# A change to a kernel

A Trainium2 kernel in Tile. Each change is traced through the code before it is run; then its result is given, and at the end why.

## The inputs

From the reference program:

~~~python
D_MODEL = 1024
BATCH = 1
SEQ = 512
DEPTH = 2
GRID_W = 64
CTX_LEN = 256
ATTN_HEADS = 4
ATTN_HEAD_DIM = 64
ATTN_V_DIM = 2 * ATTN_HEAD_DIM
ATTN_WIDTH = ATTN_HEADS * ATTN_V_DIM
QK_WIDTH = ATTN_HEADS * 2 * ATTN_HEAD_DIM
POOL_WINDOWS = (2, 4, 8, 16)
POOL_WIDTH = D_MODEL // 4
POOL_GROUP = POOL_WIDTH // len(POOL_WINDOWS)
CONV_WIDTH = D_MODEL // 4
CONV_KERNEL = 31
CONV_PAD = CONV_KERNEL // 2
MIX_WIDTH = ATTN_WIDTH + POOL_WIDTH + CONV_WIDTH
IN_WIDTH = 2 * QK_WIDTH + ATTN_WIDTH + POOL_WIDTH + 2 * CONV_WIDTH
SPLITS = (QK_WIDTH, 2 * QK_WIDTH, 2 * QK_WIDTH + ATTN_WIDTH,
          2 * QK_WIDTH + ATTN_WIDTH + POOL_WIDTH,
          2 * QK_WIDTH + ATTN_WIDTH + POOL_WIDTH + CONV_WIDTH)
FFN_HIDDEN = ((8 * D_MODEL + 3 * 256 - 1) // (3 * 256)) * 256
ROPE_THETA = 10000.0
EPS = 1e-6
BLOCK_Q = 128
DEPTH_2 = 1
V_HEAD_DIM = 128
QK_NOPE_DIM = 128
QK_ROPE_DIM = 64
Q_LORA_RANK = 256
KV_LORA_RANK = 256
MLA_HEADS = D_MODEL // (2 * V_HEAD_DIM)
def setup_inputs(seed=0):
    out = dict(first_inputs(seed))
    for name, value in second_inputs(seed + 1).items():
        if name != "x":
            out[name + "_2"] = value
    return out
def setup_inputs(seed=0):
    import zlib
    import numpy as np
    out = dict(_drawn_inputs(seed))
    spreads = {}
    factors = {'b_mod': 3.061,
     'norm1_g': 8.0,
     'q_norm_g': 8.0,
     'k_norm_g': 8.0,
     'lambda_q1': 6.71,
     'lambda_k1': 8.0,
     'lambda_q2': 27.064,
     'lambda_k2': 2.846,
     'subln_g': 46.277,
     'pool_scale': 8.0,
     'conv_dw_b': 64.0,
     'conv_ln_g': 64.0,
     'conv_ln_b': 64.0,
     'norm2_g': 6.446,
     'ctx_2': 6.376,
     'c_ctx_2': 2.701,
     'b_mod_2': 2.929,
     'g_norm_mix_2': 4.187,
     'g_norm_ffn_2': 16.298,
     'g_q_norm_2': 24.841,
     'w_uq_2': 3.503,
     'g_kv_norm_2': 24.499,
     'lb_fwd_2': 8.0,
     'lb_bwd_2': 8.0,
     'g_hgrn_norm_2': 44.445}
    for name, (base, spread) in spreads.items():
        noise = np.random.default_rng([zlib.crc32(name.encode()), seed]).standard_normal(out[name].shape)
        drawn = base * np.exp(spread * noise) if base else spread * noise
        out[name] = __import__('jax').numpy.asarray(drawn.astype(out[name].dtype))
    for name, factor in factors.items():
        out[name] = (out[name] * factor).astype(out[name].dtype)
    return out
~~~

## The kernel

This version passes the check below. Parts that the changes do not touch are left out, as marked.

~~~python
import math
from contextlib import ExitStack
import numpy as np
import concourse.bass as bass
import concourse.tile as tile
from concourse import mybir
from concourse._compat import with_exitstack
F32 = mybir.dt.float32
F32R = mybir.dt.float32r
I32 = mybir.dt.int32
AF = mybir.ActivationFunctionType
ALU = mybir.AluOpType
AX = mybir.AxisListType
PSUM = bass.MemoryType.PSUM
D = 1024
NX = 512
NCX = 256
NT = NX + NCX
KD = D // 128
FF = 2816
NJ = FF // 128
EPS = 1e-6
WINDOWS = (2, 4, 8, 16)
TAPS = 31
PAD = TAPS // 2
CONV_VECTOR_TAPS = 6
CTX = slice(0, NCX)
LAT = slice(NCX, NT)
def _cols(v):
    return np.ascontiguousarray(np.asarray(v, np.float32).reshape(-1, 128).T)
def _ktile(w):
    k, n = w.shape
    return np.ascontiguousarray(w.reshape(k // 128, 128, n).transpose(1, 0, 2)).reshape(128, -1)
PV_ITEMS = [
# ... lines 35 to 43 left out
PV_OFF = {}
# ... lines 45 to 48 left out
PV_N = _o
def _axial():
    theta = np.float32(10000.0)
    half = 32
    inv = theta ** (-np.arange(0, half, 2, dtype=np.float32) / np.float32(half))
    row = np.repeat(np.arange(8), 64).astype(np.float32)
    col = np.tile(np.arange(64), 8).astype(np.float32)
    ang = np.concatenate([row[:, None] * inv, col[:, None] * inv], axis=-1)
    return np.cos(ang), np.sin(ang)
def _shape_constants():
# ... lines 59 to 76 left out
    L = 256
# ... lines 78 to 98 left out
    o["c2T"] = _ktile(a["ctx_2"][0].T)
# ... lines 100 to 165 left out
        for j0, jn, cn in DOWN[l]:
# ... lines 167 to 170 left out
DOWN = [
# ... lines 172 to 175 left out
class Weights:
    def __init__(self, k, specs, ahead=1):
        self.k, self.specs, self.ahead = k, specs, ahead
        self.done, self.used, self.q = 0, 0, []
    def _load(self, spec):
# ... lines 181 to 184 left out
        if kind == "mod":
            raws = []
            for s in halves:
                raw = k.p_raw.tile([128, hn], F32, tag="raw", name="raw")
# ... lines 189 to 192 left out
        hi = p.tile([128, n], F32R, tag="whi", name="whi")
        lo = p.tile([128, n], F32R, tag="wlo", name="wlo")
        for s in halves:
            raw = k.p_raw.tile([128, hn], F32, tag="raw", name="raw")
# ... lines 197 to 200 left out
    def next(self, key):
        while self.done < min(len(self.specs), self.used + 1 + self.ahead):
            self.q.append(self._load(self.specs[self.done][1:]))
            self.done += 1
        assert self.specs[self.used][0] == key, (self.specs[self.used][0], key)
        self.used += 1
        return self.q.pop(0)
class K:
    def __init__(self, tc, ins, out, ctx, dbg=None, stop=None):
        self.tc, self.nc, self.I, self.out, self.ctx = tc, tc.nc, ins, out, ctx
        self.dbg, self.stop = dbg, stop
        self.pending = []
    def mm3(self, ps, lh, ll, rh, rl, start, stop, after=None):
        mm = self.nc.tensor.matmul
        i = mm(ps, lhsT=lh, rhs=rh, start=start, stop=False)
        if after is not None:
            self.order(i, after)
        mm(ps, lhsT=lh, rhs=rl, start=False, stop=False)
        return mm(ps, lhsT=ll, rhs=rh, start=False, stop=stop)
    def order(self, ins, after):
        self.tc.add_manual_dep(
            ins.ins, after.ins.name,
            mybir.DependencyInfo(mybir.DependencyClass.NoSync, mybir.DependencyReason.DATA), reason="bank")
    def pv(self, name, i=None, n=1):
        o, w = PV_OFF[name]
        if i is None:
            return self.PV[:, o:o + w]
        return self.PV[:, o + i:o + i + n]
    def ps(self, shape, tag="pj"):
        return self.p_ps.tile(shape, F32, tag=tag, name=tag, bufs=2)
    def any_ps(self, shape, tags=("pj", "ap")):
        self.bank = (getattr(self, "bank", 0) + 1) % len(tags)
        return self.ps(shape, tags[self.bank])
    def s2(self, shape, name="s2t"):
        return self.p_ps.tile(shape, F32, tag="s2", name=name, bufs=2)
    def tmp(self, tag, shape):
        return self.p_tmp.tile(shape, F32, tag=tag, name=tag, bufs={"nm": 2, "sq": 2, "ev": 2}.get(tag, 1))
    def small(self, shape, name="smallt"):
        return self.p_small.tile(shape, F32, tag="small", name=name)
    def rsqrt(self, src, scale, n, tag="rs"):
        nc = self.nc
        v, y, t = [self.p_small.tile([128, 8], F32, tag=tag + c, name=tag + c, bufs=4)[:, 0:n] for c in "vyt"]
        nc.vector.tensor_scalar(out=v, in0=src, scalar1=scale, scalar2=EPS, op0=ALU.mult, op1=ALU.add)
        nc.vector.tensor_scalar(out=t.bitcast(I32), in0=v.bitcast(I32), scalar1=1, scalar2=None, op0=ALU.logical_shift_right)
        nc.vector.tensor_scalar(out=y.bitcast(I32), in0=t.bitcast(I32), scalar1=-1.0, scalar2=float(0x5F3759DF), op0=ALU.mult, op1=ALU.add)
        for _ in range(3):
            nc.vector.scalar_tensor_tensor(out=t, in0=y, scalar=-0.5, in1=y, op0=ALU.mult, op1=ALU.mult)
            nc.vector.tensor_tensor(out=t, in0=t, in1=v, op=ALU.mult)
            nc.vector.scalar_tensor_tensor(out=y, in0=t, scalar=1.5, in1=y, op0=ALU.add, op1=ALU.mult)
        return y
    def colsum(self, ps, chunks):
        nc = self.nc
        last = None
        for t in range(ps.shape[1]):
            for i, c in enumerate(chunks):
                j = nc.tensor.matmul(ps[:, t, :], lhsT=c[:, t * 128:t * 128 + 128], rhs=self.ones, start=i == 0, stop=i == len(chunks) - 1)
                if last is not None and i == 0:
                    self.order(j, last)
                last = j
    def rstd_rows(self, chunks, n, scale, r=None, tag="ap"):
        nt = n // 128
        ps = self.ps([128, nt, 128], tag)
        self.colsum(ps, chunks)
        y = self.rsqrt(ps[:, :, 0], scale, nt)
        if r is None:
            r = self.ps([128, n], tag)
        for t in range(nt):
            self.nc.tensor.transpose(r[:, t * 128:t * 128 + 128], y[:, t:t + 1].to_broadcast([128, 128]), self.ident)
        return r
    def split(self, hi, lo, src, lo_eng=None):
        self.nc.scalar.copy(out=hi, in_=src)
        (lo_eng or self.nc.vector).tensor_tensor(out=lo, in0=src, in1=hi.bitcast(F32), op=ALU.subtract)
    def cond(self, l, a, b):
        nc = self.nc
        t = self.cond_t[l]
        nc.vector.memset(t, 0.0)
        for i, n in enumerate((a, b)):
            nc.scalar.activation(out=t[:, :, i], in_=self.pv(n), func=AF.Silu)
    def mod_slot(self, l, s):
        nc = self.nc
        raw = [r.rearrange("p (k n) -> p k n", k=4) for r in self.WM.next(("mod", l, s))]
        ps = self.ps([128, 256])
        for k in range(KD):
            g = 32 * (k % 4)
            nc.tensor.matmul(ps[g:g + 32], lhsT=self.cond_t[l][:, k, :], rhs=raw[k // 4][:, k % 4, :],
                             start=k < 4, stop=k >= 4, tile_position=(0, g))
        ev = self.tmp("ev", [128, 256])
        def post():
            nc.scalar.copy(out=ev, in_=ps)
        def post2():
            pt = self.ps([128, 2, 128])
            for i in range(2):
                nc.tensor.transpose(pt[:, i, :], ev[:, i * 128:i * 128 + 128], self.ident)
            m = self.MOD[l][:, 2 * s:2 * s + 2, :]
            nc.vector.tensor_reduce(out=m, in_=pt.rearrange("p c (j r) -> p c r j", j=4)[:, :, 0:2, :], axis=AX.X, op=ALU.add)
            bc = lambda ap: ap.unsqueeze(2).to_broadcast([128, 2, 2])
            nc.vector.tensor_tensor(out=m, in0=m, in1=bc(self.pv(f"b_mod{l}", 2 * s, 2)), op=ALU.add)
            q = s // 4
            if q in (1, 4):
                g = bc(self.pv(f"n{1 if q == 1 else 2}g{l}", 2 * (s % 4), 2))
                nc.vector.scalar_tensor_tensor(out=m, in0=m, scalar=1.0, in1=g, op0=ALU.add, op1=ALU.mult)
        return post, post2
    def modcol(self, l, q, k, ci):
        return self.MOD[l][:, 8 * q + k, ci:ci + 1]
    def new_h(self, seg):
        n = NX if seg == "x" else NCX
        p = self.p_hx if seg == "x" else self.p_hc
        return [(p.tile([128, n], F32R, tag="h" + seg + "h", name="hh"), p.tile([128, n], F32R, tag="h" + seg + "l", name="hl"))
                for _ in range(KD)]
    def sumsq(self, chunks, n):
        nc = self.nc
        acc = self.tmp("rt", [128, n])
        for i, x in enumerate(chunks):
            sq = self.tmp("sq", [128, n]) if i else acc
            nc.scalar.activation(out=sq, in_=x, func=AF.Square)
            if i:
                nc.vector.tensor_tensor(out=acc, in0=sq, in1=acc, op=ALU.add)
        return acc
    def norm_mod(self, l, which, x, ci, dst, cols=slice(None)):
        acc = self.sumsq([x[:, k, :] for k in range(KD)], x.shape[2])
        r = self.rstd_rows([acc], x.shape[2], 1.0 / D)
        for k in range(KD):
            self.norm_apply(l, which, x, ci, dst, cols, k, r)
    def norm_apply(self, l, which, x, ci, dst, cols, k, r, pool=False):
        nc = self.nc
        qs, qa = (0, 1) if which == 1 else (3, 4)
# ... lines 327 to 334 left out
        else:
            nc.vector.scalar_tensor_tensor(out=lo, in0=t, scalar=sh, in1=hi.bitcast(F32), op0=ALU.add, op1=ALU.subtract)
    def first_norm(self, xc, xt):
        nc = self.nc
        r = self.s2([128, 1024])
        segs = [(xc, 1, self.hc, slice(None), slice(0, NCX))]
        segs += [(xt[:, :, 256 * i:256 * i + 256], 0, self.hx, slice(256 * i, 256 * i + 256), slice(512 * i + 256, 512 * i + 512)) for i in range(2)]
        for x, _, _, _, rc in segs:
# ... lines 343 to 357 left out
    def halves(self, h):
        return [[(a[:, c], b[:, c]) for a, b in h] for c in (slice(0, 256), slice(256, 512))]
    def proj_fm(self, w, co, parts, kn=KD):
        hi, lo = w
        for k in range(kn):
            for ps, h in parts:
                self.mm3(ps, hi[:, k, co:co + 128], lo[:, k, co:co + 128], h[k][0], h[k][1], k == 0, k == kn - 1)
    def proj_tm(self, w, ps, h, tok, co, n, kn=KD):
        hi, lo = w
        last = None
        for i in range(ps.shape[1]):
            t = slice(tok + i * 128, tok + i * 128 + 128)
            prev = last
            for k in range(kn):
                last = self.mm3(ps[:, i, :], h[k][0][:, t], h[k][1][:, t], hi[:, k, co:co + n], lo[:, k, co:co + n],
                                k == 0, k == kn - 1, after=prev if k == 0 else None)
    def proj_tm_group(self, w, ps, hx, hc, g, co=0, n=256, kn=KD):
        self.proj_tm(w, ps, hc if g == 0 else hx, 0 if g == 0 else (g - 1) * 256, co, n, kn)
    def wv(self, key, kn=KD):
        hi, lo = self.W.next(key)
        return hi.rearrange("p (k n) -> p k n", k=kn), lo.rearrange("p (k n) -> p k n", k=kn)
    def dump(self, name, ap):
        if self.dbg is not None and name in self.dbg:
            self.nc.sync.dma_start(out=self.dbg[name], in_=ap)
    def lam(self, l):
# ... lines 383 to 388 left out
        sm = self.p_small.tile([128, 2], F32, tag="lams", name="lams", bufs=1)
# ... lines 390 to 394 left out
    def qk_tables(self, pa, l):
# ... lines 396 to 399 left out
        g4 = pa.tile([128, 2, 64], F32, tag="g4", name="g4")
        nc.sync.dma_start(out=g4, in_=self.I["rb"][l:l + 1, 256:384].rearrange("o (a d) -> o a d", a=2).to_broadcast([128, 2, 64]))
        nc.vector.tensor_scalar(out=g4[:, 0, :], in0=g4[:, 0, :], scalar1=0.125, scalar2=None, op0=ALU.mult)
        cg = pa.tile([128, 4, 2, 64], F32, tag="cg", name="cg")
        sg = pa.tile([128, 4, 2, 64], F32, tag="sg", name="sg")
# ... lines 405 to 411 left out
    def fm_item(self, w, ct, seg, dst):
        h, c, n = seg
        p = self.ps([128, n])
        self.proj_fm(w, ct * 128, [(p, h)])
        return lambda: dst(ct, c, n, p)
    def segs(self, l, hx, hc):
        return ([(hc, 0, NCX)] if l == 0 else []) + [(h, NCX + 256 * i, 256) for i, h in enumerate(self.halves(hx))]
    def conv_dst(self, pa, l):
# ... lines 420 to 424 left out
        def gate(ct, c, n, p):
            if ct not in sb:
                sb[ct] = pa.tile([128, NT], F32, tag=f"e{ct}", name="sb", bufs=2)
            nc.scalar.activation(out=sb[ct][:, c - off:c - off + n], in_=p, func=AF.Tanh, scale=0.5)
        def value(ct, c, n, p):
            o = PAD + self.cc(c)
            nc.vector.scalar_tensor_tensor(
                out=self.uc[ct][:, o:o + n], in0=sb[ct][:, c - off:c - off + n], scalar=1.0, in1=p, op0=ALU.add, op1=ALU.mult)
        return gate, value
    def pool_dst(self, l):
        for u in self.up:
            self.nc.gpsimd.memset(u, 0.0)
        def dst(ct, c, n, p):
            o = c + 8 if (l == 0 and c < NCX) else (c + 24 if l == 0 else c - NCX + 8)
            self.nc.scalar.copy(out=self.up[ct][:, o:o + n], in_=p)
        return dst
    def cc(self, c):
        return c if self.CW == NX + NCX + PAD and c < NCX else (c + PAD if self.CW != NX else c - NCX)
    def pool_mix(self, pa, l, ct):
# ... lines 444 to 449 left out
        def means():
            for L, u, v in segs:
# ... lines 452 to 460 left out
                for hf in range(2):
# ... lines 462 to 464 left out
                    tt = self.p_small.tile([128, 2, 8], F32, tag="edge", name="edge", bufs=2)
# ... lines 466 to 474 left out
        def weights():
            pw = self.tmp("ev", [128, 128])
            nc.sync.dma_start(out=pw, in_=self.I["poolw"][l][:, 128 * ct:128 * ct + 128])
            for L, _, v in segs:
                ps = self.ps([128, L])
                nc.tensor.matmul(ps, lhsT=pw, rhs=v, start=True, stop=True)
                nc.scalar.activation(out=v, in_=ps, func=AF.Identity, scale=self.pv(f"pscale{l}", ct))
        return means, weights
    def conv_taps(self, pa, l, mix, ct, j0, j1):
        nc = self.nc
        W = self.CW
# ... lines 486 to 506 left out
        def mean():
            ps = self.ps([128, L])
            for ct in range(2):
                nc.tensor.matmul(ps, lhsT=self.ones, rhs=m[ct], start=ct == 0, stop=ct == 1)
            for ct in range(2):
                nc.vector.scalar_tensor_tensor(out=m[ct], in0=ps, scalar=-1.0 / 256, in1=m[ct], op0=ALU.mult, op1=ALU.add)
                nc.scalar.activation(out=tmp[ct], in_=m[ct], func=AF.Square)
        def norm():
            r = self.rstd_rows(tmp, L, 1.0 / 256, tag="pj")
            for ct in range(2):
                s = tmp[ct]
                nc.vector.scalar_tensor_tensor(out=m[ct], in0=m[ct], scalar=self.pv(f"lng{l}", ct), in1=r, op0=ALU.mult, op1=ALU.mult)
                nc.scalar.activation(out=s, in_=m[ct], func=AF.Tanh, scale=0.5, bias=self.LNBH[:, ct:ct + 1])
                nc.vector.tensor_scalar(out=s, in0=s, scalar1=0.5, scalar2=0.5, op0=ALU.mult, op1=ALU.add)
                nc.vector.scalar_tensor_tensor(out=m[ct], in0=m[ct], scalar=self.pv(f"lnb{l}", ct), in1=s, op0=ALU.add, op1=ALU.mult)
        return mean, norm
    def v_item(self, w, g, hx, hc, vs):
        ps = self.ps([128, 2, 256])
        self.proj_tm_group(w, ps, hx, hc, g)
        def post():
            for j in range(2):
                self.nc.scalar.copy(out=vs[j][:, 2 * g:2 * g + 2, :], in_=ps[:, :, j * 128:j * 128 + 128])
        return post
    def qk_item(self, w, g, hx, hc, post):
        ps = self.ps([128, 2, 256])
        self.proj_tm_group(w, ps, hx, hc, g)
        return post(g, ps)
    SLOT = {"g": 0, "u": 1, "p": 2, "v0": 3, "q0": 4, "q1": 5, "v1": 6, "q2": 7, "q3": 8}
    def windows(self, l):
        gr = ("0", "1", "2") if l == 0 else ("1", "2")
        fm = lambda n: [(n, ct, g) for ct in "01" for g in gr]
        tm = lambda n: [(n, g) for g in "012"]
        taps = [("t", ct, j) for ct in "01" for j in range(0, TAPS, 4)]
        mod = lambda n: [("m",)] * n
        def merge(*ls):
            out = list(ls[0])
            for extra in ls[1:]:
                n, k, r = len(out), 0, []
                for i, it in enumerate(out):
                    r.append(it)
                    while k < len(extra) * (i + 1) // n:
                        r.append(extra[k])
                        k += 1
                out = r
            return out
        q0, v0 = tm("q0"), tm("v0")
        nm = self.fill_plan[l]
        return [
            [it for n in "gu" for it in fm(n) if it[2] != "2"] + [it for n in "gu" for it in fm(n) if it[2] == "2"] + q0 + v0,
            merge(tm("q1") + fm("p"), taps[:7], mod(nm[0])),
            merge(tm("v1") + tm("q2"), taps[7:], mod(nm[1])),
            merge(tm("q3") + [("pool", 0), ("pool", 1)] + [("ln", g) for g in ((0, 1) if l == 0 else (1,))], mod(nm[2])),
            merge([("sp", int(g), k) for g in gr for k in (0, 1)], mod(nm[3])),
        ]
    def qk_post(self, pa, l, g, ps, qk, tables):
        y = pa.tile([128, 8, 64], F32, tag="y", name="y", bufs=2)
        return lambda: self.qk_norm(l, g, ps, y, tables), lambda: self.qk_turn(l, g, y, qk)
    def qk_norm(self, l, g, ps, y, tables):
# ... lines 565 to 569 left out
        ss = self.p_small.tile([128, 8], F32, tag="ss", name="ss", bufs=4)
# ... lines 571 to 591 left out
    def qk_turn(self, l, g, y, qk):
        nc = self.nc
        y4 = y.rearrange("p (t a c) d -> p t a c d", t=2, a=2)
        a0 = 1 if (l == 1 and g == 0) else 0
        pt = self.ps([128, 2, 256])
        for a in range(a0, 2):
            for t in range(2):
                nc.tensor.transpose(pt[:, a, t * 128:t * 128 + 128], y4[:, t, a].rearrange("p c d -> p (c d)"), self.ident)
        cs = slice(g * 256, g * 256 + 256)
        self.split(qk[:, a0:2, 0, cs], qk[:, a0:2, 1, cs], pt[:, a0:2])
    def softmax_exp(self, pa, s, nk, ss, tag, scale=1.0):
        nc = self.nc
        nm = self.p_small.tile([128, 1], F32, tag="nmx", name="nmx", bufs=4)
        nc.vector.tensor_reduce(out=nm, in_=s[:, 0:nk], axis=AX.X, op=ALU.max, negate=True)
        if scale != 1.0:
            nc.vector.tensor_scalar(out=nm, in0=nm, scalar1=scale, scalar2=None, op0=ALU.mult)
        e = pa.tile([128, NT], F32, tag=tag, name="e", bufs=2)
        nc.scalar.activation(out=e[:, 0:nk], in_=s[:, 0:nk], func=AF.Exp, bias=nm, scale=scale, accum_out=ss)
        return e
    def pv_product(self, pa, e, nk, v, o, after):
# ... lines 612 to 615 left out
        for j0 in range(0, nj, step):
# ... lines 617 to 619 left out
            at = pa.tile([128, 3, 128], F32, tag="at", name="at", bufs=2)
# ... lines 621 to 627 left out
    def attn_scores(self, pa, l, hd, g, i, qk, og):
# ... lines 629 to 638 left out
        ss = self.p_small.tile([128, 2], F32, tag="sa", name="sa", bufs=4)
        e = [self.softmax_exp(pa, s[c], nk, ss[:, c:c + 1], f"e{c}") for c in range(2)]
        w = self.p_small.tile([128, 2], F32, tag="rr", name="rr", bufs=4)
# ... lines 642 to 646 left out
    def attn_values(self, pa, l, hd, g, i, e, nk, v, og, mix):
# ... lines 648 to 652 left out
        junk = self.p_small.tile([128, 128], F32, tag="junk", name="junk", bufs=1)
# ... lines 654 to 659 left out
        on = pa.tile([128, 2, 128], F32, tag="on", name="on", bufs=2)
        nc.vector.tensor_tensor(out=on, in0=o, in1=r.unsqueeze(2).to_broadcast([128, 2, 128]), op=ALU.mult)
        pt = self.ps([128, 256], "ap")
# ... lines 663 to 665 left out
    def attn(self, pa, l, qk, v, mix, done):
        prev = None
        for hd in range(4):
            for g in range(0 if l == 0 else 1, 3):
                for i in range(2):
                    yield hd
                    if i == 0:
                        og = {n: self.p_small.tile([128, 2], F32, tag="g" + n, name=n, bufs=3) for n in ("r0", "ss")}
# ... lines 674 to 681 left out
        done(2)
    def flush(self, ps, x, col):
        self.nc.vector.scalar_tensor_tensor(out=x, in0=ps, scalar=col, in1=x, op0=ALU.mult, op1=ALU.add)
    def groups(self, hx, hc, xt, xc):
        g = [(hc, xc, 1)] if xc is not None else []
        return g + [(h, xt[:, :, 256 * i:256 * i + 256], 0) for i, h in enumerate(self.halves(hx))]
    def out_proj(self, l, hx, hc, xt, xc, after):
        ws = [self.wv(("out", l, s)) for s in range(4)]
        for i, (h, x, ci) in enumerate(self.groups(hx, hc, xt, xc)):
            for m in range(KD):
                ps = self.ps([128, 256])
                self.proj_fm(ws[m // 2], (m % 2) * 128, [(ps, h)])
                self.flush(ps, x[:, m, :], self.modcol(l, 2, m, ci))
            after(i if xc is not None else i + 1)
    def ffn(self, l, pf, hx, hc, xt, xc, then):
        nc = self.nc
        lo0 = NCX if xc is not None else 0
        nq = NX + lo0
        xs, cs_ = slice(lo0, nq), slice(0, lo0)
        for gi, (j0, jn, cn) in enumerate(DOWN[l]):
            gt = []
            for j in range(j0, j0 + jn):
# ... lines 704 to 724 left out
                sg = pf.tile([128, nq], F32, tag="sg", name="sg", bufs=2)
                for p, c in ([(pc, cs_)] if pc is not None else []) + [(px, xs)]:
                    nc.scalar.activation(out=sg[:, c], in_=p[:, 0], func=AF.Silu)
                    nc.vector.tensor_tensor(out=sg[:, c], in0=sg[:, c], in1=p[:, 1], op=ALU.mult)
                gh = pf.tile([128, nq], F32R, tag="gh", name="gh")
                gl = pf.tile([128, nq], F32R, tag="gl", name="gl")
                self.split(gh, gl, sg, nc.gpsimd)
                gt.append((gh, gl))
            last_group = j0 + jn == NJ
            segs = ([(cs_, xc, 1)] if xc is not None else [])
            if last_group:
                segs += [(slice(lo0 + 256 * i, lo0 + 256 * i + 256), xt[:, :, 256 * i:256 * i + 256], 0) for i in range(2)]
# ... lines 737 to 739 left out
            if last_group:
                ws = [self.wv(("dn", l, gi, s), kn=jn) for s in range(ns)]
                order = [(m, sgm) for sgm in segs for m in range(KD)]
                tags = ("pj", "s2")
            else:
# ... lines 745 to 757 left out
    def pool(self, name, bufs=1, side=None):
        return self.tc.tile_pool(name=name, bufs=bufs, side=side, reuse_waits="tile")
    def layer(self, l):
# ... lines 761 to 764 left out
        with self.pool(f"a{l}") as pa:
            self.uc = [pa.tile([128, self.CW + 2 * PAD], F32, tag="uc", name="uc", bufs=2) for ct in range(2)]
            tables = self.qk_tables(pa, l)
            with self.pool(f"mix{l}") as pmix:
                mix = [pmix.tile([128, max(self.CW, NX + 16)], F32, name=f"mix{i}") if i not in (4, 5) else None for i in range(8)]
                self.up = [pmix.tile([128, NT - off + (32 if full else 16)], F32, name=f"up{i}") for i in range(2)]
                hx, hc = self.hx, self.hc
                self.DWH = pa.tile([128, 2 * TAPS], F32, name="DWH")
                nc.gpsimd.tensor_scalar(out=self.DWH, in0=self.pv(f"dww{l}"), scalar1=0.5, scalar2=None, op0=ALU.mult)
                self.LNBH = pa.tile([128, 2], F32, name="LNBH")
# ... lines 775 to 783 left out
                def splits(g, ks):
                    for k in ks:
                        src = mix[k] if k not in (4, 5) else self.up[k - 4]
                        o = 8 if k in (4, 5) else 0
                        if g == 0:
                            self.split(hmc[k][0], hmc[k][1], src[:, o:o + NCX])
                        else:
                            if full:
                                o += NCX + (16 if k in (4, 5) else 0 if k < 4 else PAD)
                            cs = slice(256 * g - 256, 256 * g)
                            self.split(hm[k][0][:, cs], hm[k][1][:, cs], src[:, o + cs.start:o + cs.stop])
                def issue(it):
                    name = it[0]
                    if name in self.SLOT and name not in ws:
                        ws[name] = self.wv(("in", l, self.SLOT[name]))
                        if name[0] == "v":
                            v.extend(pa.tile([128, 6, 128], F32, tag="v", name="v", bufs=3) for _ in range(2))
                        if name[0] == "q":
                            qk.append(pa.tile([128, 2, 2, NT], F32R, tag="qk", name="qk", bufs=2))
# ... lines 803 to 812 left out
                        def taps():
                            with self.tc.high_priority(-1500):
                                self.conv_taps(pa, l, mix, int(it[1]), it[2], min(it[2] + 4, TAPS))
# ... lines 816 to 821 left out
                def run(items):
                    for it in items:
                        self.push(issue(it), it[0])
# ... lines 825 to 840 left out
        return hm, hmc
    def push(self, posts, name=None):
        for q in self.pending:
            q[0].pop(0)()
        self.pending = [q for q in self.pending if q[0]]
        if posts is not None:
            self.pending.append(([posts] if callable(posts) else list(posts), name))
    def flush_items(self, names=None):
        while self.pending and (names is None or any(q[1] in names for q in self.pending)):
            self.push(None)
    def mod_fill(self, n):
        for _ in range(n):
            self.push(self.mod_slot(*self.mods.pop(0)))
        self.flush_items()
    def rope2(self, y, src, tabs):
        nc = self.nc
        sh = self.tmp("sq", [128, NX])
        nc.vector.stream_shuffle(sh, src, [(i + 16) % 32 for i in range(32)])
        nc.gpsimd.tensor_tensor(out=y, in0=src, in1=tabs[:, 0, :], op=ALU.mult)
        nc.vector.tensor_tensor(out=sh, in0=sh, in1=tabs[:, 1, :], op=ALU.mult)
        nc.vector.tensor_tensor(out=y, in0=y, in1=sh, op=ALU.add)
    def lora_norm(self, src, parts, gname, dst):
        nc = self.nc
        for cols, n in parts:
            r = self.rstd_rows([self.sumsq([src[j][:, cols] for j in range(2)], n)], n, 1.0 / 256)
            for j in range(2):
                t = self.tmp("nm", [128, n])
                nc.vector.scalar_tensor_tensor(out=t, in0=src[j][:, cols], scalar=self.pv(gname, j), in1=r, op0=ALU.mult, op1=ALU.mult)
                self.split(dst[j][0][:, cols], dst[j][1][:, cols], t)
    def lower_bounds(self, pb):
        nc = self.nc
        self.LB, self.OML = [], []
        for n in ("lbf", "lbb"):
            t = self.pv(n)
            a, b = t[:, 0:4], t[:, 4:8]
            mx = pb.tile([128, 4], F32, name="lbm" + n)
            e = pb.tile([128, 2, 4], F32, name="lbe" + n)
            lb = pb.tile([128, 4], F32, name="lb" + n)
            om = pb.tile([128, 4], F32, name="om" + n)
            nc.vector.tensor_tensor(out=mx, in0=a, in1=b, op=ALU.max)
            nc.vector.tensor_tensor(out=e[:, 0], in0=a, in1=mx, op=ALU.subtract)
            nc.vector.tensor_tensor(out=e[:, 1], in0=b, in1=mx, op=ALU.subtract)
            nc.scalar.activation(out=e, in_=e, func=AF.Exp)
            nc.vector.tensor_tensor(out=mx, in0=e[:, 0], in1=e[:, 1], op=ALU.add)
            nc.vector.reciprocal(out=mx, in_=mx)
            nc.vector.tensor_tensor(out=lb, in0=e[:, 0], in1=mx, op=ALU.mult)
            nc.vector.tensor_scalar(out=om, in0=lb, scalar1=-0.5, scalar2=0.5, op0=ALU.mult, op1=ALU.add)
            nc.vector.tensor_tensor(out=lb, in0=lb, in1=om, op=ALU.add)
            self.LB.append(lb)
            self.OML.append(om)
    def hgrn_in(self, pg, i, hx, hc):
        nc = self.nc
        sig = [[], []]
        for d in range(2):
            w = self.wv(("in2", 4 * i + d))
            for j in range(2):
                s = pg.tile([128, NT], F32, tag="sig", name="sig", bufs=4)
                parts = [(self.ps([128, NCX]), hc), (self.ps([128, NX]), hx)]
                self.proj_fm(w, j * 128, parts)
                nc.scalar.activation(out=s[:, CTX], in_=parts[0][0], func=AF.Tanh, scale=0.5)
                nc.scalar.activation(out=s[:, LAT], in_=parts[1][0], func=AF.Tanh, scale=0.5)
                sig[d].append(s)
        w = self.wv(("in2", 4 * i + 2))
        v = pg.tile([128, 6, 256], F32, tag="v32", name="v32", bufs=2)
        for g in range(3):
            ps = self.ps([128, 2, 256])
            self.proj_tm_group(w, ps, hx, hc, g)
            nc.scalar.copy(out=v[:, 2 * g:2 * g + 2, :], in_=ps)
        w = self.wv(("in2", 4 * i + 3))
        hq = []
        for j in range(2):
            q = pg.tile([128, NX], F32, tag="hq", name="hq", bufs=2)
            ps = self.ps([128, NX])
            self.proj_fm(w, j * 128, [(ps, hx)])
            nc.scalar.copy(out=q, in_=ps)
            hq.append(q)
        return sig, v, hq
    def hgrn_head(self, pg, hd, sig, v, hq, out):
# ... lines 919 to 923 left out
        for d in range(2):
            f = sig[d][j]
            nc.vector.tensor_scalar(out=f, in0=f, scalar1=self.OML[d][:, hd:hd + 1], scalar2=self.LB[d][:, hd:hd + 1], op0=ALU.mult, op1=ALU.add)
            kk = pg.tile([128, NT], F32, tag="g3", name="kk", bufs=3)
            nc.vector.tensor_scalar(out=kk, in0=f, scalar1=-1.0, scalar2=1.0, op0=ALU.mult, op1=ALU.add)
            nc.scalar.activation(out=f, in_=f, func=AF.Ln)
            b = pg.tile([128, NT], F32, tag="g3", name="b", bufs=3)
# ... lines 931 to 937 left out
            dec = pg.tile([128, 12, 1], F32, tag="dec", name="dec", bufs=2)
# ... lines 939 to 942 left out
            qe = pg.tile([128, NX], F32, tag="g2", name="qe", bufs=2)
            ek = pg.tile([128, NX], F32, tag="g2", name="ek", bufs=2)
# ... lines 945 to 951 left out
            qi = pg.tile([128, NX], F32, tag="qi", name="qi", bufs=2)
# ... lines 953 to 958 left out
            klt = pg.tile([128, 6, 128], F32, tag="g3", name="klt", bufs=3)
# ... lines 960 to 973 left out
            st = pg.tile([128, 8, 128], F32, tag="st", name="st", bufs=2)
            cur = None
            for g in range(2):
# ... lines 977 to 981 left out
                for i, c in enumerate(chunks):
                    n = 6 * g + i + 1
                    p = pp[:, c % 2, i // 2]
                    dst = st[:, order[n] - 4] if n >= 4 else pg.tile([128, 128], F32, tag="stc", name="stc", bufs=2)
# ... lines 986 to 991 left out
        asum = pg.tile([128, 4, 128], F32, tag="g2", name="asum", bufs=2)
# ... lines 993 to 1004 left out
        sq = pg.tile([128, 4, 128], F32, tag="g2", name="hsq", bufs=2)
        nc.scalar.activation(out=sq, in_=po, func=AF.Square)
        ss = self.p_small.tile([128, 4], F32, tag="ss", name="ss", bufs=4)
# ... lines 1008 to 1010 left out
        pt = self.ps([128, 4, 128], "ap")
# ... lines 1012 to 1014 left out
    def block2_mix(self, pmix):
        nc = self.nc
        hx, hc = self.hx, self.hc
        both = [(CTX, NCX), (LAT, NX)]
        self.GHH = pmix.tile([128, 1], F32, name="GHH")
        nc.gpsimd.tensor_scalar(out=self.GHH, in0=self.pv("ghn"), scalar1=0.5, scalar2=None, op0=ALU.mult)
        om = [pmix.tile([128, NX], F32, name=f"om{i}") for i in range(4)]
        ckv = [pmix.tile([128, NT], F32, name=f"ckv{j}") for j in range(2)]
        kp = pmix.tile([128, NT], F32, name="kp")
        cq = [pmix.tile([128, NX], F32, name=f"cq{j}") for j in range(2)]
        with self.pool("hgrn") as pg:
            self.tri = pg.tile([128, 2, 128], I32, name="tri")
            nc.sync.dma_start(out=self.tri.rearrange("p a b -> p (a b)"), in_=self.I["k_tri"])
            self.rst = pg.tile([128, NT + 1], F32, name="rst")
            nc.gpsimd.memset(self.rst, 1.0)
            nc.gpsimd.memset(self.rst[:, 0:NT + 1:64], 0.0)
            self.AT = [pg.tile([128, 512], F32, name=f"at{d}") for d in range(2)]
            self.KH = [pg.tile([128, NX], F32, name=f"kh{d}") for d in range(2)]
            self.QL = [pg.tile([128, NX], F32, name=f"ql{d}") for d in range(2)]
            for t in self.AT + self.KH + self.QL:
                nc.gpsimd.memset(t, 0.0)
            self.lower_bounds(pg)
            self.mod_fill(self.fill_plan[2])
            p0 = self.hgrn_in(pg, 0, hx, hc)
            for hd in range(2):
                self.hgrn_head(pg, hd, *p0, om[hd])
            p1 = self.hgrn_in(pg, 1, hx, hc)
            w = self.wv(("in2", 8))
            for j in range(2):
                parts = [(self.ps([128, NCX]), hc), (self.ps([128, NX]), hx)]
                self.proj_fm(w, j * 128, parts)
                for (p, _), (c, _) in zip(parts, both):
# ... lines 1047 to 1075 left out
    def mla(self, pm, hm, ckv, kp, cq, both):
        nc = self.nc
        tabs = pm.tile([128, 2, NX], F32, name="rope2")
        nc.sync.dma_start(out=tabs.rearrange("p a b -> p (a b)"), in_=self.I["k_rope2"])
        pair = lambda n, name, tag=None, bufs=1: tuple(
            pm.tile([128, n], F32R, name=name + p, tag=(tag or name) + p, bufs=bufs) for p in "hl")
# ... lines 1082 to 1093 left out
        for hd in range(4):
            if hd % 2 == 0:
                v = pm.tile([128, 6, 256], F32, tag="v", name="v")
# ... lines 1097 to 1114 left out
            qr = pm.tile([128, NX], F32R, tag="qr", name="qr")
# ... lines 1116 to 1118 left out
            for g in range(2):
                o, last = None, None
                r = self.p_small.tile([128, 2], F32, tag="r0", name="r0", bufs=2)
                for i in range(2):
# ... lines 1123 to 1128 left out
                    ss = self.p_small.tile([128, 2], F32, tag="ss", name="ss", bufs=4)[:, 0:1]
                    e = self.softmax_exp(pm, s, NT, ss, "e0", scale)
                    nc.vector.reciprocal(out=r[:, i:i + 1], in_=ss)
                    if o is None:
                        o = self.ps([128, 2, 128], "ap")
                    last = self.pv_product(pm, e, NT, vc, o[:, i], last)
                on = pm.tile([128, 2, 128], F32, tag="on", name="on", bufs=2)
                nc.vector.tensor_tensor(out=on, in0=o, in1=r.unsqueeze(2).to_broadcast([128, 2, 128]), op=ALU.mult)
                pt = self.ps([128, 256], "ap")
                for i in range(2):
                    nc.tensor.transpose(pt[:, i * 128:i * 128 + 128], on[:, i], self.ident)
                cs = slice(g * 256, g * 256 + 256)
                self.split(hm[hd][0][:, cs], hm[hd][1][:, cs], pt)
    def load_x(self, pool, name, src, n):
        t = pool.tile([128, KD, n], F32, name=name)
        self.nc.scalar.dma_start(out=t, in_=src)
        return t
    def run(self):
        nc, tc, I = self.nc, self.tc, self.I
        es = self.ctx
        con = es.enter_context(tc.tile_pool(name="con", bufs=1))
        self.p_raw = es.enter_context(tc.tile_pool(name="raw", bufs=4))
        self.p_w = es.enter_context(tc.tile_pool(name="w", bufs=2))
        self.p_tmp = es.enter_context(tc.tile_pool(name="tmp", bufs=2))
        self.p_small = es.enter_context(tc.tile_pool(name="small", bufs=4))
        self.p_hx = es.enter_context(tc.tile_pool(name="hx", bufs=KD))
        self.p_ps = es.enter_context(tc.tile_pool(name="ps", bufs=1, space=PSUM))
        p_dram = es.enter_context(tc.tile_pool(name="dram", bufs=1, space=bass.MemoryType.DRAM))
        self.PV = con.tile([128, PV_N], F32, name="PV")
        nc.scalar.dma_start(out=self.PV, in_=I["pv"])
        self.ident = con.tile([128, 128], F32, name="ident")
        nc.scalar.dma_start(out=self.ident, in_=I["k_ident"])
        self.ones = con.tile([128, 128], F32, name="ones")
        nc.vector.memset(self.ones, 1.0)
        self.MOD = [con.tile([128, 48, 2], F32, name=f"mod{l}") for l in range(3)]
        self.cond_t = [con.tile([128, KD, 32], F32, name=f"cond{i}") for i in (0, 1)]
        self.cond_t.insert(1, self.cond_t[0])
        self.LAM = [con.tile([128, 1], F32, name=f"lam{l}") for l in range(2)]
        self.GS = [con.tile([128, 1], F32, name=f"gs{l}") for l in range(2)]
        self.cond(0, "c", "c_ctx")
        self.cond(2, "c_2", "c_ctx_2")
        plan = self.plan()
        self.W = Weights(self, [s for s in plan if s[1] != "mod"])
        self.WM = Weights(self, [s for s in plan if s[1] == "mod"])
        xs = [p_dram.tile([128, KD, NX], F32, name=f"xs{l}") for l in range(2)]
        v3 = lambda ap: ap.rearrange("p (k n) -> p k n", k=KD)
        G = lambda i: slice(256 * i, 256 * i + 256)
        def norm_x(l, which, xt, dst, i):
            self.norm_mod(l, which, xt[:, :, G(i)], 0, dst, G(i))
        def norms(l, which, xt, dst, xc=None, dstc=None):
            def f(g):
                if g == 0:
                    self.norm_mod(l, which, xc, 1, dstc)
                else:
                    norm_x(l, which, xt, dst, g - 1)
            return f
        def final(g):
            x = xt[:, :, G(g - 1)]
            r = self.rstd_rows([self.sumsq([x[:, k, :] for k in range(KD)], 256)], 256, 1.0 / D)
            for k in range(KD):
                nc.vector.scalar_tensor_tensor(out=x[:, k, :], in0=x[:, k, :], scalar=self.pv("gfin", k), in1=r, op0=ALU.mult, op1=ALU.mult)
                if k % 4 == 3:
                    (nc.sync if k == 3 else nc.scalar).dma_start(out=self.out[:, k - 3:k + 1, G(g - 1)], in_=x[:, k - 3:k + 1, :])
# ... lines 1192 to 1214 left out
        with self.pool("hc2", bufs=KD, side="right") as self.p_hc:
            with self.pool("x1") as px:
                with self.pool("wo1", bufs=2) as self.p_wo:
                    xt = self.load_x(px, "xt", xs[0], NX)
                    h2 = self.new_h("x")
                    self.out_proj(1, hm, None, xt, None, norms(1, 2, xt, h2))
                self.hc, self.hx = self.new_h("c"), self.new_h("x")
                with self.pool("c2") as pc:
                    xc = self.load_x(pc, "xc2", v3(I["c2T"]), NCX)
                    self.norm_mod(2, 1, xc, 1, self.hc)
                with self.pool("f1", bufs=16) as pf:
                    self.ffn(1, pf, h2, None, xt, None, norms(2, 1, xt, self.hx))
                self.dump("x_1", xt)
                nc.sync.dma_start(out=xs[1], in_=xt)
            if self.stop == 1:
                return
            with self.pool("mix2") as pmix:
                hm = self.block2_mix(pmix)
        with self.pool("x2") as px:
            with self.pool("wo2", bufs=2) as self.p_wo:
                xt = self.load_x(px, "xt", xs[1], NX)
                h2 = self.new_h("x")
                self.out_proj(2, hm, None, xt, None, norms(2, 2, xt, h2))
            self.dump("x_mix2", xt)
            with self.pool("f2", bufs=16) as pf:
                self.ffn(2, pf, h2, None, xt, None, final)
    def plan(self):
        I = self.I
        self.mods = [(l, s) for l in range(3) for s in (0, 4, 1, 5, 2, 6, 3, 7) + tuple(range(8, 24))]
        self.fill_plan = [(0, 6, 10, 8), (2, 6, 8, 8), 16]
        todo = list(self.mods)
        specs = []
        def mods(n):
            for _ in range(n):
                l, s = todo.pop(0)
                specs.append((("mod", l, s), "mod", I[f"w_mod{l}"][s], 2048))
        def std(key, ap, n=2048):
            specs.append((key, "w", ap, n))
        def out(l):
            for s in range(4):
                specs.append((("out", l, s), "w" if s < 2 else "wo", I[f"w_out{l}"][s], 2048))
        def ffn(l):
            o = 0
            for gi, (j0, jn, cn) in enumerate(DOWN[l]):
                for j in range(j0, j0 + jn):
                    std(("up", l, j), I[f"w_up{l}"][j])
                for s in range(D // cn):
                    n = jn * cn
                    std(("dn", l, gi, s), I[f"w_dn{l}"][o:o + 128 * n].rearrange("(p n) -> p n", p=128), n)
                    o += 128 * n
        def first(l):
            seen = set()
            for it in sum(self.windows(l), []):
                if it[0] == "m":
                    mods(1)
                elif it[0] in self.SLOT and it[0] not in seen:
                    seen.add(it[0])
                    s = self.SLOT[it[0]]
                    std(("in", l, s), I[f"w_in{l}"][s])
        mods(8)
        first(0)
        out(0)
        ffn(0)
        first(1)
        out(1)
        ffn(1)
        mods(self.fill_plan[2])
        in2 = lambda i: std(("in2", i), I["w_in2"][i])
        for i in range(4):
            in2(i)
        for i in range(4, 8):
            in2(i)
        in2(8)
        std(("kpe",), I["w_kpe"], 1024)
        in2(9)
        in2(10)
        in2(11)
        std(("ukv",), I["w_ukv"])
        std(("uq",), I["w_uq"])
        out(2)
        ffn(2)
        return specs
INPUTS = (
# ... lines 1298 to 1301 left out
def model_kernel(ctx: ExitStack, tc, ins, out):
    K(tc, ins, out, ctx).run()
def kernel(**inputs):
# ... lines 1305 to 1309 left out
    for k in INPUTS:
        a = arrays[f"in_{k}"]
        ins[k] = nc.dram_tensor(f"in_{k}", a.shape, mybir.dt.from_np(a.dtype), kind="ExternalInput").ap()
    out = nc.dram_tensor("out_0", (128, KD, NX), F32, kind="ExternalOutput").ap()
# ... lines 1314 to 1319 left out
~~~

## The check

Each version is built for the chip and then run in the instruction-level simulator with its race detector on. The run must end, and the outputs must be finite and agree with the reference within bounds. A version can fail by a data race, a semaphore race, a deadlock, NaN or inf, wrong values, a read of memory that it has not written, or a refusal by the build. The simulator fills memory that was never written with NaN and refuses most reads of bytes that still belong to an earlier tile. Tile gives a tile its slot at its first write; tiles of one tag take their slots in the order in which the code first writes them, while other ready work may be reordered; a deadlock over slots is found when the kernel is built.

## Change 1, to the kernel above

~~~diff
--- before.py
+++ after.py
@@ -276,10 +276,10 @@
         nc.vector.memset(t, 0.0)
         for i, n in enumerate((a, b)):
             nc.scalar.activation(out=t[:, :, i], in_=self.pv(n), func=AF.Silu)
-    def mod_slot(self, l, s):
+    def mod_slot(self, l, s, tag="pj"):
         nc = self.nc
         raw = [r.rearrange("p (k n) -> p k n", k=4) for r in self.WM.next(("mod", l, s))]
-        ps = self.ps([128, 256])
+        ps = self.ps([128, 256], tag)
         for k in range(KD):
             g = 32 * (k % 4)
             nc.tensor.matmul(ps[g:g + 32], lhsT=self.cond_t[l][:, k, :], rhs=raw[k // 4][:, k % 4, :],
@@ -288,7 +288,7 @@
         def post():
             nc.scalar.copy(out=ev, in_=ps)
         def post2():
-            pt = self.ps([128, 2, 128])
+            pt = self.ps([128, 2, 128], tag)
             for i in range(2):
                 nc.tensor.transpose(pt[:, i, :], ev[:, i * 128:i * 128 + 128], self.ident)
             m = self.MOD[l][:, 2 * s:2 * s + 2, :]
@@ -531,6 +531,8 @@
         ps = self.ps([128, 2, 256])
         self.proj_tm_group(w, ps, hx, hc, g)
         return post(g, ps)
+    MODS_MIX = [(0, 4, 4, 4), (0, 4, 4, 0)]
+    MODS_FFN = [[1] * 4 + [0] * 2 + [1] * 16, [1] * 8 + [2] * 8 + [0] * 6, [0] * NJ]
     SLOT = {"g": 0, "u": 1, "p": 2, "v0": 3, "q0": 4, "q1": 5, "v1": 6, "q2": 7, "q3": 8}
     def windows(self, l):
         gr = ("0", "1", "2") if l == 0 else ("1", "2")
@@ -550,7 +552,7 @@
                 out = r
             return out
         q0, v0 = tm("q0"), tm("v0")
-        nm = self.fill_plan[l]
+        nm = self.MODS_MIX[l]
         return [
             [it for n in "gu" for it in fm(n) if it[2] != "2"] + [it for n in "gu" for it in fm(n) if it[2] == "2"] + q0 + v0,
             merge(tm("q1") + fm("p"), taps[:7], mod(nm[0])),
@@ -693,7 +695,7 @@
                 self.proj_fm(ws[m // 2], (m % 2) * 128, [(ps, h)])
                 self.flush(ps, x[:, m, :], self.modcol(l, 2, m, ci))
             after(i if xc is not None else i + 1)
-    def ffn(self, l, pf, hx, hc, xt, xc, then):
+    def ffn(self, l, pf, hx, hc, xt, xc, then, at=None):
         nc = self.nc
         lo0 = NCX if xc is not None else 0
         nq = NX + lo0
@@ -730,6 +732,9 @@
                 gl = pf.tile([128, nq], F32R, tag="gl", name="gl")
                 self.split(gh, gl, sg, nc.gpsimd)
                 gt.append((gh, gl))
+                self.mod_fill(self.MODS_FFN[l][j], "ap", j == j0 + jn - 1)
+                if at and j in at:
+                    at[j]()
             last_group = j0 + jn == NJ
             segs = ([(cs_, xc, 1)] if xc is not None else [])
             if last_group:
@@ -848,10 +853,11 @@
     def flush_items(self, names=None):
         while self.pending and (names is None or any(q[1] in names for q in self.pending)):
             self.push(None)
-    def mod_fill(self, n):
+    def mod_fill(self, n, tag="pj", flush=True):
         for _ in range(n):
-            self.push(self.mod_slot(*self.mods.pop(0)))
-        self.flush_items()
+            self.push(self.mod_slot(*self.mods.pop(0), tag))
+        if flush:
+            self.flush_items()
     def rope2(self, y, src, tabs):
         nc = self.nc
         sh = self.tmp("sq", [128, NX])
@@ -1034,7 +1040,6 @@
             for t in self.AT + self.KH + self.QL:
                 nc.gpsimd.memset(t, 0.0)
             self.lower_bounds(pg)
-            self.mod_fill(self.fill_plan[2])
             p0 = self.hgrn_in(pg, 0, hx, hc)
             for hd in range(2):
                 self.hgrn_head(pg, hd, *p0, om[hd])
@@ -1139,8 +1144,8 @@
                     nc.tensor.transpose(pt[:, i * 128:i * 128 + 128], on[:, i], self.ident)
                 cs = slice(g * 256, g * 256 + 256)
                 self.split(hm[hd][0][:, cs], hm[hd][1][:, cs], pt)
-    def load_x(self, pool, name, src, n):
-        t = pool.tile([128, KD, n], F32, name=name)
+    def load_x(self, pool, name, src, n, bufs=None):
+        t = pool.tile([128, KD, n], F32, name=name, bufs=bufs)
         self.nc.scalar.dma_start(out=t, in_=src)
         return t
     def run(self):
@@ -1167,9 +1172,9 @@
         self.GS = [con.tile([128, 1], F32, name=f"gs{l}") for l in range(2)]
         self.cond(0, "c", "c_ctx")
         self.cond(2, "c_2", "c_ctx_2")
-        plan = self.plan()
-        self.W = Weights(self, [s for s in plan if s[1] != "mod"])
-        self.WM = Weights(self, [s for s in plan if s[1] == "mod"])
+        self.W = Weights(self, self.plan())
+        self.mods = [(l, s) for l in range(3) for s in (0, 4, 1, 5, 2, 6, 3, 7) + tuple(range(8, 24))]
+        self.WM = Weights(self, [(("mod", l, s), "mod", I[f"w_mod{l}"][s], 2048) for l, s in self.mods])
         xs = [p_dram.tile([128, KD, NX], F32, name=f"xs{l}") for l in range(2)]
         v3 = lambda ap: ap.rearrange("p (k n) -> p k n", k=KD)
         G = lambda i: slice(256 * i, 256 * i + 256)
@@ -1219,11 +1224,9 @@
                     h2 = self.new_h("x")
                     self.out_proj(1, hm, None, xt, None, norms(1, 2, xt, h2))
                 self.hc, self.hx = self.new_h("c"), self.new_h("x")
-                with self.pool("c2") as pc:
-                    xc = self.load_x(pc, "xc2", v3(I["c2T"]), NCX)
-                    self.norm_mod(2, 1, xc, 1, self.hc)
-                with self.pool("f1", bufs=16) as pf:
-                    self.ffn(1, pf, h2, None, xt, None, norms(2, 1, xt, self.hx))
+                with self.pool("f1", bufs=15) as pf:
+                    xc2 = self.load_x(pf, "xc2", v3(I["c2T"]), NCX, 1)
+                    self.ffn(1, pf, h2, None, xt, None, norms(2, 1, xt, self.hx), {13: lambda: self.norm_mod(2, 1, xc2, 1, self.hc)})
                 self.dump("x_1", xt)
                 nc.sync.dma_start(out=xs[1], in_=xt)
             if self.stop == 1:
@@ -1240,14 +1243,7 @@
                 self.ffn(2, pf, h2, None, xt, None, final)
     def plan(self):
         I = self.I
-        self.mods = [(l, s) for l in range(3) for s in (0, 4, 1, 5, 2, 6, 3, 7) + tuple(range(8, 24))]
-        self.fill_plan = [(0, 6, 10, 8), (2, 6, 8, 8), 16]
-        todo = list(self.mods)
         specs = []
-        def mods(n):
-            for _ in range(n):
-                l, s = todo.pop(0)
-                specs.append((("mod", l, s), "mod", I[f"w_mod{l}"][s], 2048))
         def std(key, ap, n=2048):
             specs.append((key, "w", ap, n))
         def out(l):
@@ -1265,20 +1261,16 @@
         def first(l):
             seen = set()
             for it in sum(self.windows(l), []):
-                if it[0] == "m":
-                    mods(1)
-                elif it[0] in self.SLOT and it[0] not in seen:
+                if it[0] in self.SLOT and it[0] not in seen:
                     seen.add(it[0])
                     s = self.SLOT[it[0]]
                     std(("in", l, s), I[f"w_in{l}"][s])
-        mods(8)
         first(0)
         out(0)
         ffn(0)
         first(1)
         out(1)
         ffn(1)
-        mods(self.fill_plan[2])
         in2 = lambda i: std(("in2", i), I["w_in2"][i])
         for i in range(4):
             in2(i)
~~~

### Trace

1. The diff, hunk by hunk.
- `mod_slot` takes `tag`: accumulator `ps` and transpose tile `pt` in PSUM tag `pj` or `ap`.
- New tables `MODS_MIX` and `MODS_FFN`; `windows` reads `MODS_MIX[l]`.
- `ffn` gains `at`, and after each `gt.append` calls `mod_fill(..., "ap", j == j0 + jn - 1)`, then possibly `at[j]()`.
- `mod_fill` gains tag and flush.
- `block2_mix` loses its fill.
- `load_x` gains `bufs`.
- `run` builds `self.mods` and the `WM` specs itself.
- Pool `f1` drops from 16 to 15 bufs, gains `xc2`, and absorbs the `c2` norm at j=13.
- `plan` loses all mod bookkeeping.

2. Does the number of mods still meet the list? Before: 8 + (0+6+10+8) + (2+6+8+8) + 16 = 72. After: 8 at the start, 12 in mix 0, then `[1]*4+[0]*2+[1]*16` gives 20 over 22 entries, total 40. Mix 1 adds 8, total 48. `[1]*8+[2]*8+[0]*6` gives 24 over 22 entries, total 72. Layer 2 adds zeros. `pop(0)` never meets an empty list. The initial 8 sit in left-out lines of `first_norm`, but the old `mods(8)` fixes that count. `WM` specs come from the same list in the same order, so the assert on the key in `next` holds.

3. Is every MOD column written before it is read? The order in a layer is slots 0,4,1,5,2,6,3,7, then 8 to 23, with q = s // 4.
- Layer 0: after the mix, 20 are issued, through slot 19, so q=0..4 exist. `out_proj` reads q=2, and the second norm reads q=3 and 4.
- q=5 (slots 20 to 23) is issued at j=0..3 of the FFN, ahead of the first down product, provided the first group has at least 4 entries. `DOWN` is left out; the zeros at j=4 and 5 fit a group boundary after that point. At the group's last j the flush argument is true, so all `post2` writes are issued before the down flush.
- Layer 1: 16 mods fall in j=6..21, slots 0..7 and 8..15. The last j flushes, and `then` runs afterwards, reading q=0 and 1. Mix 1 adds slots 16..23, so its q=4 and 5 precede `out_proj(1)`.
- Layer 2: j=0..7 issues slots 0,4,1,5,2,6,3,7; j=8..15 issues 8..23. The rest of the program finds all 24.

4. Layer 0's slots 16 to 19 are now issued in the last window. Are their posts emitted before `out_proj(0)`? Each later `push` pops one post, and a final flush would sit in the left-out tail of `layer`. The old last window also pushed mods, but the flush itself is not printed. This remains an unseen line and is not counted as a fault.

5. At j=13, are q=0 and 1 of layer 2 complete? By the end of `mod_fill` at j=13, 8 + 2*6 = 20 mods have been pushed. Pushing the 20th runs `post2` of the 18th and `post` of the 19th. Pending at most are the 19th and 20th, which lie in slots 18 and 19. The first eight have had their `post2`, so `MOD[2]` q=0 and 1 are written. The read of `modcol(2, ...)` is of written bytes, and Tile orders it behind the vector writes.

6. PSUM tag `ap`, two slots. Call three mods A, B, C. Program order is A.ps, B.ps, A.post, C.ps, A.post2 (A.pt), B.post. C.ps takes the slot freed by A.post. A.pt waits for B.ps to be released by B.post, which comes later in the text. Is that a cycle? B.post is a scalar copy into `ev`; A.ev holds one of two slots and B.ev takes the other. It does not depend on A.pt. The tag order puts nothing between `ev` and `ap` tiles here, so B.post is free to run first. Next, C.ev waits for A.ev, released by A's transposes, which wait only for B.post. This closes in a chain, not a loop, and the removed fill of 16 had the same chain on `pj`.

7. The norm at j=13 between pending mods: one `ap` slot may hold the 20th mod's `ps`. `rstd_rows` takes the other for the column sum, `rsqrt` reads it, then `r` takes the slot that this frees. `norm_apply` reads `r` and frees it. Mod 21's `ps` follows. Then the 19th's `pt` waits for the 20th's post, whose `ev` slot was freed by the 18th's `post2`. No step waits on something that needs `r` to stay. If j=13 ends a group, nothing is pending at all.

8. Does FFN up work collide on `ap`? The lines making `px` and `pc` are partly left out. At most one `ap` accumulator stays unread across a j boundary, leaving a slot; group ends flush before the down product. The last group uses `pj` and `s2`. Pools give each live tile its own bank, so no collision follows.

9. Raw slots: `WM.next` keeps one mod ahead, two raws out of four. A weight load uses the other two and frees them once its hi/lo conversion gets a `whi`/`wlo` slot, freed by matmuls of an earlier j. The current mod's raws are released by its own eight matmuls, which wait for no later load. Two mods in one j repeat this. No cycle.

10. The mod matmuls write `ps[g:g+32]` for g = 0, 32, 64, 96, start at k<4, stop at k>=4. The Trainium skill's page on PSUM gives the zero region as bank by quadrant, so each quadrant's start clears only its own bits. With `ap` the shape is unchanged: 1 KiB per partition, one bank; `pt` is 1 KiB.

11. `gh` and `gl` with 15 bufs: a group's tiles all live until its down product, so a group over 15 would hang. The last group holds all `D // cn` weight tiles at once in two slots, so cn is at least 512 and, at 2048 columns, jn at most 4. Earlier groups total at least 18 and their split is left out. A 16-wide group is possible only in unseen text.

12. Space: the `f1` pool was 16*2*2 KiB + 4 = 68 KiB; now 60 + 4 + 8 = 72 KiB, since `xc2` is 8*256*4 bytes with one buf. Raw 16, w 32, tmp about 12, hx 32, hc2 16, xt 16 bring this near 196 KiB, with `con` and `small` adding several. The Trainium skill's SBUF page leaves about 208 KiB. The exact total needs `PV_N`, which is left out; a near fit, with no overflow shown.

13. `self.hc` tiles are now first written at j=13. Their pool `hc2` encloses both the FFN and block 2, and their first reader after the norm is `block2_mix`. `self.hx` reuses the slots of `h2` only after the last up matmuls, when `norms(2, 1)` writes it. `xc2` arrives by the DMA in `load_x` ahead of its Square reads, and nothing writes it otherwise.

14. Weighing: no printed line yields a fault. The riskiest new access is the j=13 norm reading `MOD[2]`, closed by the count in step 5. Residual risks are the unseen `DOWN` groups against 15 bufs, the layer's final flush and the space margin. The forecast is a pass.

Verdict before the run: it passes the check (chance of passing: 74 in 100).

### Result

The version passed the check.

## Why change 1 passed

A near version read memory that it had not written, or went out of bounds:

~~~text
RuntimeError: Attempt to read data for sbuf tensor mod2_86 (id: 11) accessed memory that's uninitialized
~~~

From that version to this one:

~~~diff
--- before.py
+++ after.py
@@ -696,5 +696,5 @@
                 self.flush(ps, x[:, m, :], self.modcol(l, 2, m, ci))
             after(i if xc is not None else i + 1)
-    def ffn(self, l, pf, hx, hc, xt, xc, then):
+    def ffn(self, l, pf, hx, hc, xt, xc, then, at=None):
         nc = self.nc
         lo0 = NCX if xc is not None else 0
@@ -734,4 +734,6 @@
                 gt.append((gh, gl))
                 self.mod_fill(self.MODS_FFN[l][j], "ap", j == j0 + jn - 1)
+                if at and j in at:
+                    at[j]()
             last_group = j0 + jn == NJ
             segs = ([(cs_, xc, 1)] if xc is not None else [])
@@ -1143,6 +1145,6 @@
                 cs = slice(g * 256, g * 256 + 256)
                 self.split(hm[hd][0][:, cs], hm[hd][1][:, cs], pt)
-    def load_x(self, pool, name, src, n):
-        t = pool.tile([128, KD, n], F32, name=name)
+    def load_x(self, pool, name, src, n, bufs=None):
+        t = pool.tile([128, KD, n], F32, name=name, bufs=bufs)
         self.nc.scalar.dma_start(out=t, in_=src)
         return t
@@ -1223,9 +1225,7 @@
                     self.out_proj(1, hm, None, xt, None, norms(1, 2, xt, h2))
                 self.hc, self.hx = self.new_h("c"), self.new_h("x")
-                with self.pool("c2") as pc:
-                    xc = self.load_x(pc, "xc2", v3(I["c2T"]), NCX)
-                    self.norm_mod(2, 1, xc, 1, self.hc)
-                with self.pool("f1", bufs=16) as pf:
-                    self.ffn(1, pf, h2, None, xt, None, norms(2, 1, xt, self.hx))
+                with self.pool("f1", bufs=15) as pf:
+                    xc2 = self.load_x(pf, "xc2", v3(I["c2T"]), NCX, 1)
+                    self.ffn(1, pf, h2, None, xt, None, norms(2, 1, xt, self.hx), {13: lambda: self.norm_mod(2, 1, xc2, 1, self.hc)})
                 self.dump("x_1", xt)
                 nc.sync.dma_start(out=xs[1], in_=xt)
~~~

The likeliest place to break was the context norm of block 2. `norm_mod(2, 1, ...)` reads shift and scale q=0 and q=1 of `MOD[2]`, columns 0 to 15, which slots 0 to 7 of layer 2 write.

The original kernel had popped 8 + 24 + 24 = 56 mods before `ffn(1)`. That is 48 for layers 0 and 1 plus exactly those eight slots, so the norm could stand in front of the FFN. The new tables pop 8 + 12 + 20 + 8 = 48 by then, so no column of `MOD[2]` exists yet.

The near version kept `self.norm_mod(2, 1, xc, 1, self.hc)` there, and its message names `mod2_86` as uninitialized. Tile can order a read only behind writes already traced, so issue order in the code decides.

The passing version moves the norm to `{13: lambda: ...}`, called by `at[j]()` after that j's `mod_fill`. By then `[1] * 8 + [2] * 8 + [0] * 6` has pushed 8 + 2*6 = 20 mods. The `post2` of slot 7 has been issued by the 10th push, at j=8. The rule comes from the code and the message.

On a chip. No chip run of this version is shown, and a pass in the simulator leaves that open.

The trace in hindsight. Steps 2, 3 and 5 decided it: the counts of 48 before `ffn(1)` and 20 at j=13, with at most the 19th and 20th mods pending, recount correctly. The near version's message confirms that this read was the exposed one.

Steps 2, 4, 8, 11 and 12 leaned on left-out lines: the initial 8, the flush at the end of `layer`, `px` and `pc`, `DOWN`, and `PV_N`. The pass settles that the build finds no slot deadlock with 15 bufs, that the pools fit, and that no unwritten `MOD` column is read. Step 3 could have added that j=8 is the earliest trip safe without a group-end flush.

To carry over. When producer work is spread later through a loop, count how many items have had their final write issued, deferred callbacks included, at each consumer's place in the code, especially a consumer that stands before the loop.
